# A change to a kernel

A Trainium2 kernel in raw Bass. Each change is traced through the code before it is run; then its result is given, and at the end why.

## The inputs

From the reference program:

~~~python
D_MODEL = 1024
BATCH = 1
SEQ = 256
DEPTH = 2
N_META = 16
GRID_W = 64
Q_BLOCK = 128
HEAD_DIM = 64
A_HEADS = D_MODEL // 256
A_VDIM = 2 * HEAD_DIM
B_HEADS = D_MODEL // 128
B_KV_HEADS = 2
C_HEADS = D_MODEL // 64
C_KV_HEADS = 2
WINDOW = 128
D_FF = 4 * D_MODEL
REL_BUCKETS = 32
REL_MAX_DIST = 128
REL_HEADS = A_HEADS + C_HEADS
ROPE_THETA = 10000.0
ROPE_AXIS_DIM = HEAD_DIM // 2
EPS = 1e-6
NEG_INF = -1e30
N_EVEN = (DEPTH + 1) // 2
N_ODD = DEPTH // 2
A_Q = A_HEADS * 2 * HEAD_DIM
A_K = A_HEADS * 2 * HEAD_DIM
A_V = A_HEADS * A_VDIM
B_Q = B_HEADS * HEAD_DIM
B_K = B_KV_HEADS * HEAD_DIM
B_V = B_KV_HEADS * HEAD_DIM
EVEN_SPLITS = (A_Q, A_Q + A_K, A_Q + A_K + A_V, A_Q + A_K + A_V + B_Q, A_Q + A_K + A_V + B_Q + B_K)
EVEN_IN = A_Q + A_K + A_V + B_Q + B_K + B_V
EVEN_MIX = A_HEADS * A_VDIM + B_HEADS * HEAD_DIM
C_Q = C_HEADS * HEAD_DIM
C_K = C_KV_HEADS * HEAD_DIM
ODD_SPLITS = (C_Q, C_Q + C_K)
ODD_IN = C_Q + 2 * C_K
ODD_MIX = C_HEADS * HEAD_DIM
def setup_inputs(seed=0):
    out = dict(first_inputs(seed))
    for name, value in second_inputs(seed + 1).items():
        if name != "x":
            out[name + "_2"] = value
    return out
def setup_inputs(seed=0):
    import zlib
    import numpy as np
    out = dict(_drawn_inputs(seed))
    spreads = {}
    factors = {'qk_norm': 2.93,
     'sinks': 8.0,
     'kv_norm_2': 4.58,
     'attn_norm_2': 8.0,
     'router_group_b_2': 6.098,
     'router_expert_b_2': 8.0}
    for name, (base, spread) in spreads.items():
        noise = np.random.default_rng([zlib.crc32(name.encode()), seed]).standard_normal(out[name].shape)
        drawn = base * np.exp(spread * noise) if base else spread * noise
        out[name] = __import__('jax').numpy.asarray(drawn.astype(out[name].dtype))
    for name, factor in factors.items():
        out[name] = (out[name] * factor).astype(out[name].dtype)
    return out
~~~

## The kernel

This version passes the check below. Parts that the changes do not touch are left out, as marked.

~~~python
import math
from contextlib import ExitStack
import numpy as np
import concourse.bass as bass
from concourse import mybir
F32 = mybir.dt.float32
F32R = mybir.dt.float32r
I32 = mybir.dt.int32
BF16 = mybir.dt.bfloat16
ALU = mybir.AluOpType
ACT = mybir.ActivationFunctionType
AX = mybir.AxisListType
# ... lines 13 to 64 left out
def constants():
# ... lines 66 to 122 left out
    first, room = np.zeros(EXPERTS, f), np.zeros(EXPERTS, f)
    for at, (step, row, rows) in enumerate(list(FIXED_ROWS) + [RANK_ROWS[r] for r in BY_PLACE]):
        first[at], room[at] = P * step + row, rows
# ... lines 126 to 136 left out
def program(nc, A, out, dbg=None):
# ... lines 138 to 145 left out
        before = {}
# ... lines 147 to 706 left out
    after = area(4 * PAIRS, 4, PAIRS)
# ... lines 708 to 741 left out
    psum = ctx.enter_context(nc.psum_tensor("psum", [P, 8, 512], F32))
# ... lines 743 to 841 left out
                    sp.wait_ge(*tile_free(t["after"]))
# ... lines 843 to 1091 left out
    def _(pe):
# ... lines 1093 to 1106 left out
        def keep_busy(o, n):
            for _ in range(n):
                pe.matmul(o[:, 0:REAL], const("ones"), cst[:, 0:REAL], start=True, stop=True)
        def columns(key, high, low, T, split=None, idle=0):
            o = take(key)
            keep_busy(o, idle)
            c0 = uses[key]["quarter"]
            per = 2 if T == REAL else 1
            for c in range(per):
                pe.wait_ge(wl_ready, c0 + c + 1)
                for k in range(KC):
                    if split is not None and c == 0:
                        pe.wait_ge(xl_ready, split_base[split] + (k + 1))
# ... lines 1120 to 1122 left out
        def opening(split, blocks, one_bank, high, low):
            b = split_base[split]
# ... lines 1125 to 1145 left out
        def open_pair(key, high, low, split, idle=0):
            o = take(key)
            keep_busy(o, idle)
            c0 = uses[key]["quarter"]
            opening(split, [(o[:, 0:REAL], c0), (o[:, REAL:2 * REAL], c0 + 1)], True, high, low)
# ... lines 1151 to 1230 left out
        def half_product(key, chunks, first, last):
# ... lines 1232 to 1234 left out
            for k in chunks:
# ... lines 1236 to 1238 left out
                mm = three(o[:, 0:T0], c0, 0, w, xh[:, k, :], xl[:, k, :], first and k == chunks[0], last and k == chunks[-1])
            if last:
# ... lines 1241 to 1282 left out
        keep_busy(take(("ob", 0)), 8)
# ... lines 1284 to 1291 left out
        def mlp(l):
# ... lines 1293 to 1297 left out
            split = ["norm1", "norm3"][l]
            for e in ("act", "dve"):
                pe.wait_ge(drained[e], m[e])
            if l:
                keep_busy(psum[:, 0, :], 3)
            def up(b, c, parity, first=False, second=False):
                if first:
                    where = [psum[:, 0, 0:T], psum[:, 1, 0:T] if nu == 4 else psum[:, 0, T:2 * T]]
                    opening(split, [(o, c + q) for q, o in enumerate(where)], nu == 2, xh[:, :, c0:T0], xl[:, :, c0:T0])
# ... lines 1307 to 1334 left out
            if l:
                keep_busy(psum[:, 2, :], 3)
# ... lines 1337 to 1352 left out
        keep_busy(take(("kdup1", 0)), 5)
# ... lines 1354 to 1399 left out
        def half_product1(key, chunks, first, last):
# ... lines 1401 to 1403 left out
            for k in chunks:
                pe.wait_ge(xl_ready, split_base["att1"] + k + 1)
                for c in range(2):
# ... lines 1407 to 1411 left out
                    mm = pe.matmul(o[:, c * REAL:(c + 1) * REAL], wh[:, c0 % 4, w], xhr[:, k, :], start=False,
                                   stop=(last and k == chunks[-1]), skip_group_check=True)
            if last:
# ... lines 1415 to 1524 left out
                pe.wait_ge(wl_ready, c0 + c + 1)
                for k in range(KC):
                    if n % 4 == 0 and c == 0 and k % 4 == 0:
                        pe.wait_ge(xl_ready, split_base["ret"] + 8 * (n // 4) + k + 4)
                    mm = three(halves[c], c0 + c, k, slice(k * P, (k + 1) * P), yh[:, half, :][:, k, :],
                               yl[:, half, :][:, k, :], k == 0, k == KC - 1)
                mm.then_inc(psum_full, 1)
                if n == 7 and c == 0:
                    router_scores(0, (4, 5))
        def experts(l):
            M = moe[l]
            router_scores(l, (6,))
            router_sums(l, 0)
            router_sums(l, 6)
            router_scores(l, (7,))
            router_sums(l, 7).then_inc(psum_full, 1)
            def keep_tokens(b):
                take(("moe_acc", l, b))
                return pe.matmul(psum[:, 4 + b, :].rearrange("p (c t) -> p c t", c=2), const("ident"),
                                 hT[:, 2 * b:2 * b + 2, META:T0], start=True, stop=True)
            for n in range(4):
                if n == 3:
                    keep_tokens(0)
                    keep_tokens(1)
                o = take(("nat", l, n))
                tt, fh = n // 2, n % 2
                for c in range(4):
                    mm = pe.transpose(o[:, c * P:(c + 1) * P], xn[:, 4 * fh + c, META + tt * P:META + (tt + 1) * P],
                                      const("ident"))
                mm.then_inc(psum_full, 1)
            o = take(("rank", l))
            pe.wait_ge(rank_w_ready, l + 1)
            pe.wait_ge(sel_ready, l + 1)
            before, ones = rank_w[:, 0, :], rank_w[:, 1, :]
            pe.matmul(o[:, 0:16], before, sel16[:, 0, :], start=True, stop=True)
            pe.matmul(o[:, 16:32], ones, sel16[:, 0, :], start=True, stop=False)
            pe.matmul(o[:, 16:32], before, sel16[:, 1, :], start=False, stop=True)
            pe.matmul(o[:, 32:48], ones, sel16[:, 0, :], start=True, stop=False)
            pe.matmul(o[:, 32:48], ones, sel16[:, 1, :], start=False, stop=True).then_inc(psum_full, 1)
            keep_tokens(2)
            keep_tokens(3).then_inc(M["kept"], 1)
            def scatter(done=False, chunks=range(KC)):
                for c in chunks:
                    for high, part in enumerate((yel, yeh)):
                        mm = pe.matmul(psum[:, 4 + c // 2, REAL * (c % 2):REAL * (c % 2) + REAL],
                                       part[:, c * P:(c + 1) * P], oht[:, :], start=False, stop=done and high == 1,
                                       skip_group_check=True)
                    if done and c % 2:
                        mm.then_inc(psum_full, 1)
                return mm
            def gather(first=False):
                for c in range(KC):
                    for tt in range(2):
                        mm = pe.matmul(psum[:, c // 4, P * (c % 4):P * (c % 4) + P], xnat[:, tt, c * P:(c + 1) * P],
                                       oh[:, tt, :], start=(tt == 0), stop=(tt == 1))
                    if first and c == 3:
                        mm.then_inc(M["half"], 1)
                mm.then_inc(M["pe"], 5 if first else 1)
            HALVES = ((0, HALF, 0), (HALF, P, 1))
            WIDE = ((0, 32, 0), (32, 64, 0), (64, 96, 0), (96, P, 1))
            ALONE = ((0, P, 0),)
            SMALL = ((0, 32, 0), (32, 64, 1), (64, 96, 2), (96, P, 2))
            FOUR = ((0, 32, 0), (32, 64, 1), (64, 96, 2), (96, P, 3))
            def spread_over(ranges, w, per, bank, x_, k, cols, start, stop):
                for a, b, x in ranges:
                    mm = pe.matmul(psum[a:b, bank, :], x_[:, k, a:b], chunk(w[x], per, k, cols), start=start, stop=stop)
                return mm
            take(("gather", l))
            got(("nat", l, 3))
            pe.wait_ge(M["onehot"], 1)
            gather(True)
            def late_routing():
                o = take(("rows", l))
                pe.wait_ge(rows_in, l + 1)
                pe.matmul(o, const("ones"), dg[:, :, :, :].rearrange("p a b q -> p (a b q)"), start=True,
                          stop=True).then_inc(psum_full, 1)
                o = take(("slotw", l))
                pe.wait_ge(slotw_in, l + 1)
                for tt in range(2):
                    for kk in range(2):
# ... lines 1605 to 1613 stand in the diff
                            pe.wait_ge(moe_half[l][s], 16)
                    w = [s for s, _ in tiles]
                    for k in range(KC):
                        if g == 0 and k == 4:
                            pe.wait_ge(M["xe_dve"], p + 1)
                        mm = spread_over(ranges, w, 8, g, xe, k, slice(0, 512), k == 0, k == KC - 1)
                        if first and g == 0 and k == 3:
                            mm.then_inc(M["four_gates"], 1)
                    mm.then_inc(M["pe"], 2 if first and g == 1 else 1)
                    if first and g == 0:
                        late_routing()
                if not first:
                    pe.wait_ge(M["y_low"], p + 1)
                    pe.wait_ge(M["oht"], p + 1)
                    scatter().then_inc(M["pe"], 1)
                pe.wait_ge(M["hidden"], p + 1)
                if first:
                    got(("rows", l))
                    got(("slotw", l))
                for f in range(4):
                    mm = pe.transpose(psum[:, 2, f * P:(f + 1) * P], hs[:, f * P:(f + 1) * P], const("ident"))
                mm.then_inc(M["pe"], 1)
                if not last:
# ... lines 1637 to 1642 stand in the diff
                if downs_split is not None and not last:
                    for s, _ in downs:
                        pe.wait_ge(moe_half[l][s], downs_split * 16)
                for x in range(8):
                    f, half = (x // 2, x % 2) if x < 4 or not last else (2 + x % 2, x // 2 - 2)
                    if last and x == 4:
                        for s, _ in downs:
                            pe.wait_ge(moe_half[l][s], downs_split * 16)
                    mm = spread_over(ranges, w, 4, 2 + half, hmid, f, slice(512 * half, 512 * half + 512), f == 0, f == 3)
                    if last and f == 3:
                        mm.then_inc(M["pe"], 1)
                if not last:
                    mm.then_inc(M["pe"], 1)
            step(0, HALVES, ((0, 1), (3, 1)), ((1, 1), (4, 1)), ((2, 1), (5, 1)), first=True)
# ... lines 1657 to 1671 stand in the diff
                scatter(True, range(4 * half, 4 * half + 4))
        experts(0)
        def turned(name, n, raw):
            if name == "mk" and n == 0:
                pe.wait_ge(again_loaded, 16)
            o = take((name + "rot", n))
            got((name, n))
            pe.matmul(o, const("rotm"), raw, start=True, stop=True).then_inc(psum_full, 1)
        for n in range(4):
            if n == 0:
                open_pair(("mk", 0), xhr, xlr, "norm7", 4)
            else:
                columns(("mk", n), xhr, xlr, REAL)
            if n == 1:
                sums(7)
            if n >= 1:
                turned("mk", n - 1, mtmp[:, (n - 1) % 2, :])
        turned("mk", 3, mtmp[:, 1, :])
        pe.wait_ge(xn_ready, xn_base[7] + 8)
        def values2(j, tt):
            rows(("mv", j, tt), weights(("kv", 2 + j)), 0, 512, xn, META + tt * P, META + (tt + 1) * P)
        def half_product2(key, chunks):
            o = take(key)
            c0 = uses[key]["quarter"]
            pe.wait_ge(wl_ready, c0 + 1)
            for k in chunks:
                pe.wait_ge(xl_ready, split_base["moba"] + k + 1)
                for c in range(2):
                    w = slice(2 * P * (k % 4) + P * c, 2 * P * (k % 4) + P * c + P)
                    out_ = o[:, c * REAL:(c + 1) * REAL]
                    pe.matmul(out_, wl[:, c0 % 4, w], xhr[:, k, :], start=(k == chunks[0] and c == 0), stop=False,
                              skip_group_check=True)
                    pe.matmul(out_, wh[:, c0 % 4, w], xlr[:, k, :], start=False, stop=False, skip_group_check=True)
                    mm = pe.matmul(out_, wh[:, c0 % 4, w], xhr[:, k, :], start=False, stop=(k == chunks[-1]),
                                   skip_group_check=True)
            mm.then_inc(psum_full, 1)
        def last_output2(key, chunks):
            take(key)
            c0 = uses[key]["quarter"]
            pe.wait_ge(wl_ready, c0 + 1)
            pe.wait_ge(xl_ready, split_base["moba"] + chunks[-1] + 1)
            for c in range(2):
                for k in chunks:
                    a = 2 * P * (k % 4) + P * c
                    mm = three(psum[:, (3, 7)[c], 0:REAL], c0, k, slice(a, a + P), xhr[:, k, :], xlr[:, k, :],
                               k == chunks[0], k == chunks[-1])
                mm.then_inc(psum_full, 1)
                if c == 0:
                    router_scores(1, (4, 5))
        for tt in range(2):
            values2(0, tt)
        open_pair(("mq", 0), xhr, xlr, "xq")
        columns(("mq", 1), xhr, xlr, REAL)
        turned("mq", 0, mtmp[:, 0, :])
        for s in range(HEADS2 + 3):
            if s < HEADS2:
                pe.wait_ge(rope_done, 6 + 4 + s // 2 + 1)
                o = take(("mscore", s))
                pe.matmul(o[:, 0:P], mq[:, s, 0:P], mk[:, s, 0:P], start=True, stop=True)
                pe.matmul(o[:, P:384], mq[:, s, P:REAL], mk[:, s, :], start=True, stop=True).then_inc(psum_full, 1)
            if s in ROT2:
                turned("mq", ROT2[s], mtmp[:, ROT2[s] % 2, :])
            if s in FILL2:
                key = FILL2[s]
                if key[0] == "mv":
                    values2(*key[1:])
                elif key[0] == "mq":
                    columns(key, xhr, xlr, REAL)
                else:
                    half_product2(key, range(4))
            if 2 <= s < HEADS2 + 2:
                g = s - 2
                o = take(("mturn", g))
                pe.wait_ge(mprob, g + 1)
                for a, t in ((0, 0), (P, 1), (REAL, 1)):
                    mm = pe.transpose(o[:, a:a + P], mS[:, g % 3, a:a + P], const("ident"))
                mm.then_inc(psum_full, 1)
            if s >= 3:
                g = s - 3
                o = take(("mpv", g))
# ... lines 1752 to 1774 left out
    def _(act):
# ... lines 1776 to 1933 left out
        def mlp(l):
# ... lines 1935 to 1939 left out
            def split(x, i):
# ... lines 1941 to 1964 left out
            def step(b, parity, ahead):
                for q in range(4):
                    ahead(q)
                    relu_piece(b + 1, q, 1 - parity)
                for q in range(4):
                    ahead(4 + q)
                    high(b + 1, q, 1 - parity)
# ... lines 1972 to 1984 left out
            step(1, 1, static(1))
            with act.Fori(1, 3) as i:
                for x in range(2):
                    step(i * 2 + x, x, lambda q: split(4 + 8 * x + q + AHEAD, i))
            done[0] = m["quarter"] + 4 + 8 * (FFB - 2) + AHEAD
            step(FFB - 2, 0, static(FFB - 2))
# ... lines 1991 to 2191 left out
    def _(v):
# ... lines 2193 to 2377 left out
        def mlp(l):
# ... lines 2379 to 2383 left out
            def split(x, i):
# ... lines 2385 to 2396 left out
            def sums(b, q, last=False):
                for x in range(dq):
                    n = dq * q + x
                    v.wait_ge(psum_full, mlp_full_any(l, "down", b, q, dq - 1 - x) if last
# ... lines 2401 to 2405 left out
            def step(b, parity, ahead):
                for q in range(4):
                    ahead(q)
                for q in range(4):
                    ahead(4 + q)
                    low_hidden(b + 1, q, 1 - parity)
                    sums(b, q)
# ... lines 2413 to 2419 left out
            step(0, 0, static(0))
            step(1, 1, static(1))
            with v.Fori(1, 3) as i:
                for x in range(2):
                    step(i * 2 + x, x, lambda q: split(4 + 8 * x + q + AHEAD, i))
            done[0] = m["quarter"] + 4 + 8 * (FFB - 2) + AHEAD
            step(FFB - 2, 0, static(FFB - 2))
            for q in range(4):
                split_weights(m["quarter"] + 60 + q + 1 + AHEAD)
                sums(FFB - 1, q, last=True)
# ... lines 2430 to 2617 left out
            v.tensor_copy(rank_w[:, 0, :], const("before"))
# ... lines 2619 to 2943 left out
~~~

## The check

Each version is built for the chip and then run in the instruction-level simulator with its race detector on. The run must end, and the outputs must be finite and agree with the reference within bounds. A version can fail by a data race, a semaphore race, a deadlock, NaN or inf, wrong values, a read of memory that it has not written, or a refusal by the build. The simulator fills memory that was never written with NaN and refuses most reads of bytes that still belong to an earlier tile.

## Change 1, to the kernel above

~~~diff
--- before.py
+++ after.py
@@ -1605,9 +1605,10 @@
                         mm = pe.matmul(o[:, 0:PAIRS], mdoh[:, 2 * tt + kk, :], cw[:, 2 * tt + kk, :],
                                        start=(tt + kk == 0), stop=(tt + kk == 2))
                 mm.then_inc(psum_full, 1)
-            def step(p, ranges, gates, ups, downs, first=False, split=False, downs_split=None, last=False):
+            def step(p, ranges, gates, ups, downs, first=False, split=False, downs_split=None, last=False, idle=(0, 0, 0)):
                 pe.wait_ge(M["xe_act"], p + 1)
                 for g, tiles in enumerate((gates, ups)):
+                    keep_busy(psum[:, 3, :], idle[g])
                     for s, loads in tiles:
                         pe.wait_ge(moe_w[l][s], loads * 48 if s == PIECED else loads * 16 + (16 if s == TABLES and l else 0))
                         if split and s in (0, 3):
@@ -1637,6 +1638,7 @@
                     pe.wait_ge(M["onehot"], p + 2)
                     gather()
                 pe.wait_ge(M["turned"], p + 1)
+                keep_busy(psum[:, 2, :], idle[2])
                 for s, loads in downs:
                     pe.wait_ge(moe_w[l][s], loads * 16)
                 w = [s for s, _ in downs]
@@ -1657,15 +1659,15 @@
             step(1, SMALL, ((6, 1), (7, 1), (0, 2)), ((8, 1), (9, 1), (3, 2)), ((1, 2), (4, 2), (2, 2)), split=True)
             step(2, ALONE, ((5, 2),), ((6, 2),), ((7, 2),))
             step(3, FOUR, ((0, 3), (8, 2), (9, 2), (3, 3)), ((1, 3), (4, 3), (2, 3), (5, 3)),
-                 ((6, 3), (7, 3), (0, 4), (3, 4)))
-            step(4, WIDE, ((8, 3), (9, 3)), ((4, 4), (5, 4)), ((1, 4), (2, 4)))
+                 ((6, 3), (7, 3), (0, 4), (3, 4)), idle=(0, 6, 10))
+            step(4, WIDE, ((8, 3), (9, 3)), ((4, 4), (5, 4)), ((1, 4), (2, 4)), idle=(2, 5, 0))
             pe.wait_ge(route_ready, l + 1)
             extra = pe.value_load(pairs_i[0:1, 0:1], min_val=0, max_val=PAIRS - STEPS)
             with pe.Fori(STEPS - 2, extra + (STEPS - 1)) as p:
                 step(p, HALVES, ((0, p), (3, p)), ((6, p - 1), (7, p - 1)), ((4, p), (5, p)), downs_split=p - 4)
             p, loads = extra + (STEPS - 1), extra + (STEPS - 2)
             step(p, WIDE, ((0, p), (3, p)), ((6, loads), (7, loads)), ((4, p), (5, p)), downs_split=extra + (STEPS - 5),
-                 last=True)
+                 last=True, idle=(0, 5, 0))
             pe.wait_ge(M["oht"], extra + (STEPS + 1))
             for half in range(2):
                 pe.wait_ge(M["y_low"], extra + (STEPS + 1 + half))
~~~

### Trace

1. The diff, hunk by hunk.
   - Hunk 1: `step` gains `idle=(0, 0, 0)`. After the `xe_act` wait, each of the two passes (g=0 gates, g=1 ups) first runs `keep_busy(psum[:, 3, :], idle[g])`, which writes PSUM bank 3, columns 0:REAL.
   - Hunk 2: after the `turned` wait, `keep_busy(psum[:, 2, :], idle[2])` writes bank 2.
   - Hunk 3: step 3 gets (0, 6, 10), step 4 gets (2, 5, 0) and the last step gets (0, 5, 0). Other calls keep zeros. No semaphore increment is added.

2. Operands. `keep_busy` issues `pe.matmul(o[:, 0:REAL], const("ones"), cst[:, 0:REAL], start=True, stop=True)`. The passing code already calls it on `psum[:, 0, :]` and `psum[:, 2, :]`, so the slice form is the same. The output stays inside one 512-column bank. `range(0)` issues nothing for steps 0, 1, 2 and the looped steps. `idle[g]` only takes g in {0, 1}. The shapes raise no suspicion.

3. Bank 2 at step 3, ten matmuls. Who last used it? `pe.transpose(psum[:, 2, f * P:(f + 1) * P], hs...)` writes it, and an engine copies it to `hmid`. The step then runs `pe.wait_ge(M["turned"], p + 1)`, value 4, before the fill, and the downs use `hmid` right after that wait. The preceding y in bank 2 was covered by `pe.wait_ge(M["y_low"], p + 1)`, ahead of those transposes. The next group there starts with `start=(f == 0)`. By the PSUM page of the Trainium skill, `first_mm` clears the bits and overwrites, so no dummy sum leaks in. Bank 2 closes at the `turned` wait.

4. Bank 3: who writes it in a step? The downs do: `spread_over(ranges, w, 4, 2 + half, hmid, f, ...)` with half=1 gives bank 3, all 512 columns over the quadrants in `ranges`. The result is y for that step, later consumed as `yeh`/`yel` in `scatter`. PE reads those as SBUF operands, so another engine must first read bank 3. PE learns of that through `y_low`.

5. Which y does `y_low >= p + 1` cover? After the last step p = extra + STEPS - 1, the tail waits for `extra + (STEPS + 1 + half)`, that is p+2 and then p+3. The y of step q therefore reaches q+2. Inside step p the wait for p+1 is for q = p-1, and the `scatter` after it consumes step p-1's y. So bank 3 still belongs to step p-1's y until that wait.

6. Where does the new write sit? Order in step 4: `wait xe_act >= 5`; two fills in bank 3; gates into bank 0; five fills in bank 3; ups into bank 1; only then `wait y_low >= 5`, then `scatter`. Step 3 has six fills before its ups, ahead of `y_low >= 4`. The last step has five before `y_low >= p + 1`. All these fills precede the releasing wait.

7. Could an earlier wait order them? `xe_act >= 5` reports the gathered tokens for step 4. Their source is `gather()` in step 3, issued after `onehot >= p + 2` (5) and before `turned` and the downs. The gather's own increment lets the copies from banks 0 and 1 run while PE is still computing step 3's y. Meeting `xe_act` therefore needs no read of step 3's bank 3. `xe_dve >= p + 1`, at g=0, k=4, has the same source and precedes the g=1 fills, with the same gap. The copy order on ScalarE and VectorE is in left-out lines. No printed line places the y reads before these increments, and the separate `y_low` wait is the one that names them.

8. Could the weight waits serve? `moe_w[l][s]` counts loads in multiples of 16. They report that weights landed, and no printed wait ties them to a y read. At g=0 the fills come before even that wait. PE queue order only orders PE's own writes: downs, then fill. It does not hold back an engine still reading bank 3.

9. Effect. In step 3 the six fills overwrite columns 0:256 of bank 3, output columns 512:768 of step 2's y, possibly before or during its split. In step 4 two fills follow the downs of step 3 almost directly. The PSUM page says a TensorE write and a VectorE or ScalarE read on the same bank and quadrant at once is a collision, and that PSUM must be guarded by semaphore per bank. The data could also be replaced by dummy sums.

10. Increment counts are untouched: `M["pe"]`, `four_gates` and `psum_full` sit on the same instructions as before. No hang follows.

11. Forecast: bank 2 holds by `turned`. Bank 3 is written ahead of the `y_low` wait that releases it, first at step 3 before the ups. The unordered PE write against the engine's y read should be reported as a data race before wrong values are compared. The remaining doubt is the unseen order of the y and xe copies.

Verdict before the run: it fails with a data race (chance of passing: 17 in 100).

### Result

The version failed with a data race.

~~~text
PsumBankConflict: PSUM bank conflict (core 0): PE WRITE(psum) and the earlier DVE READ(psum) both use PSUM bank 3, partitions 0-31, and nothing orders them: the earlier instruction is DVE instruction #1085 and engine PE is only synchronized with DVE instructions through #1082.
Prior Instruction I-15291 : DVE TensorScalarPtr wait:S[moe0_y_high]>=R[DVE_tmp_15254] out=[dt.float32r@results_low_set:[[1024, 128], [1, 1024]]] in=[dt.float32@psum_set+1024:[[4096, 128], [1, 1024]], dt.float32@arena_set+10129:[[13312, 128], [1, 1]], dt.float32@results_high_set:[[1024, 128], [1, 1024]]] op0=AluOpType.mult reverse0=False op1=AluOpType.subtract reverse1=False apply_transpose=False is_tensor_scalar_addr=False is_scalar_tensor_tensor=True is_tensor_tensor_scan=False negate_second_output=False  update:S[moe0_y_low]++1
Current Instruction I-8492 :  PE Matmult out=[dt.float32@psum_set+1536:[[4096, 128], [1, 256]]] in=[dt.float32@constants_sb_set:[[5048, 128], [1, 256]], dt.float32@constants_sb_set+128:[[5048, 128], [1, 128]]] start_tensor_calc=True stop_tensor_calc=True tile_size=(128, 128) tile_position=(0, 0) 
~~~

## Trying a fix

Step 6 found this fault. DVE #1085, the `TensorScalarPtr` that raises `moe0_y_low`, reads two banks from `psum_set+1024`; the fill writes `psum_set+1536`, bank 3, while PE has synchronized with DVE only through #1082. A repair needs a bank already released: `g`, written next anyway.

~~~diff
--- before.py
+++ after.py
@@ -1609,5 +1609,5 @@
                 pe.wait_ge(M["xe_act"], p + 1)
                 for g, tiles in enumerate((gates, ups)):
-                    keep_busy(psum[:, 3, :], idle[g])
+                    keep_busy(psum[:, g, :], idle[g])
                     for s, loads in tiles:
                         pe.wait_ge(moe_w[l][s], loads * 48 if s == PIECED else loads * 16 + (16 if s == TABLES and l else 0))
~~~

The gates already write bank 0 after `xe_act`, and the ups bank 1 after the `xe_dve` wait at `k == 4`; the fills now use those banks under the same waits, and `k == 0` restarts each group. Counts and `y_low` stay. The risk is that a weight wait, which the fills precede, also ordered an unseen read of bank 0 or 1; the bank 2 fill after `turned` was perhaps not reached. Both look unlikely. Chance of passing: 90 in 100.

The patched version passed the check.

The run confirms on the simulator, not on a chip, that fills in bank `g` pass; the patch cures the fault with no new wait or semaphore, and all fill counts stay. Neither reserve led to a failure, and the bank 2 fill passes after `turned`; whether the failing run had reached that fill is not shown. A released bank is one repair, not the only one that could order the write: holding the fill until its `y_low` wait would order it too. No fill was tested alone, and which reads release banks 0 and 1 rests on left-out copies.

## Why change 1 failed

The rule is in the message and on the PSUM page of the Trainium skill: guard by bank × quadrant. Before the change, in every step after step 0, no printed PE write in `step` reached bank 3 ahead of the `y_low` wait; the downs follow it. Step 0 has no earlier step's y and skips that wait. A chip could go wrong too, since a TensorE write meeting a VectorE read there at the same time raises `PSUM_COLLISION`, and the read mostly returns wrong data.

The trace in hindsight. The forecast was right. Steps 4, 5 and 6 decided it, and they hold: y of step q is released at q+2, and the fills in bank 3 stand ahead of that wait.

Step 7 rested on left-out lines for the copy order; the result settles that doubt for the reported fill. Step 11's "first at step 3" is not confirmed by the message, which names no step. The bank 2 fill of step 3 remains in the patched version and passes there.

To carry over. When a PE write is added, a dummy matmul included, find for its PSUM bank and quadrants a semaphore wait that shows the last access by another engine has finished, and check that it stands before the write on the PE queue. A wait that reports another bank's copy counts only if the increment it waits for is itself ordered after that access has finished.
